# A change to a kernel

A Trainium2 kernel in Tile. Each change is traced through the code before it is run; then its result is given, and at the end why.

## The inputs

From the reference program:

~~~python
D_MODEL = 1024
BATCH = 1
SEQ = 512
DEPTH = 2
N_MIXERS = 2
N_A_LAYERS = (DEPTH + 1) // 2
N_B_LAYERS = DEPTH // 2
HG_EXPAND = 128
HG_HEADS = D_MODEL // HG_EXPAND
HG_KDIM = HG_EXPAND
HG_VDIM = D_MODEL // HG_HEADS
HG_CHUNK = 32
ATT_HEAD_DIM = 128
ATT_HEADS = D_MODEL // ATT_HEAD_DIM
DILATED_GROUPS = ((128, 1), (512, 4), (2048, 16))
N_GROUPS = len(DILATED_GROUPS)
ATT_QKV_COLS = N_GROUPS * 3 * ATT_HEADS * ATT_HEAD_DIM
ROPE_THETA = 500000.0
ROPE_DIM = ATT_HEAD_DIM // 4
D_FF = -(-(8 * D_MODEL) // (3 * 256)) * 256
NORM_EPS = 1e-6
kernel_name = 'hybrid_hgrn2_dilated_attn_block'
_drawn_inputs = setup_inputs
def setup_inputs(seed: int = 0) -> dict:
    key = jax.random.key(seed)
    ks = jax.random.split(key, 16)
    D = D_MODEL
    nrm = jax.random.normal
    x = nrm(ks[0], (BATCH, SEQ, D), jnp.float32)
    c = nrm(ks[1], (BATCH, D), jnp.float32)
    offset = jax.random.randint(ks[2], (BATCH, 1), 0, 1024, dtype=jnp.int32)
    positions = offset + jnp.arange(SEQ, dtype=jnp.int32)[None, :]
    ada_w = nrm(ks[3], (DEPTH, D, 6 * D), jnp.float32) * (0.5 * D ** -0.5)
    ada_b = nrm(ks[4], (DEPTH, 6 * D), jnp.float32) * 0.02
    norm_g = 1.0 + 0.05 * nrm(ks[5], (DEPTH, 4, D), jnp.float32)
    hgrn_w_in = nrm(ks[6], (N_A_LAYERS, D, 4 * D), jnp.float32) * D ** -0.5
    hgrn_lower_bounds = 1.0 + 0.5 * nrm(ks[7], (N_A_LAYERS, D), jnp.float32)
    hgrn_norm_g = 1.0 + 0.05 * nrm(ks[8], (N_A_LAYERS, D), jnp.float32)
    hgrn_w_out = nrm(ks[9], (N_A_LAYERS, D, D), jnp.float32) * D ** -0.5
    attn_w_in = nrm(ks[10], (N_B_LAYERS, D, ATT_QKV_COLS), jnp.float32) * D ** -0.5
    attn_w_out = nrm(ks[11], (N_B_LAYERS, D, D), jnp.float32) * D ** -0.5
    ffn_w_in = nrm(ks[12], (DEPTH, D, 2 * D_FF), jnp.float32) * D ** -0.5
    ffn_w_out = nrm(ks[13], (DEPTH, D_FF, D), jnp.float32) * D_FF ** -0.5
    return {'x': x, 'c': c, 'positions': positions, 'ada_w': ada_w, 'ada_b': ada_b,
            'norm_g': norm_g, 'hgrn_w_in': hgrn_w_in, 'hgrn_lower_bounds': hgrn_lower_bounds,
            'hgrn_norm_g': hgrn_norm_g, 'hgrn_w_out': hgrn_w_out, 'attn_w_in': attn_w_in,
            'attn_w_out': attn_w_out, 'ffn_w_in': ffn_w_in, 'ffn_w_out': ffn_w_out}
def setup_inputs(seed=0):
    import zlib
    import numpy as np
    out = dict(_drawn_inputs(seed))
    spreads = {}
    factors = {}
    for name, (base, spread) in spreads.items():
        noise = np.random.default_rng([zlib.crc32(name.encode()), seed]).standard_normal(out[name].shape)
        drawn = base * np.exp(spread * noise) if base else spread * noise
        out[name] = jnp.asarray(drawn.astype(out[name].dtype))
    for name, factor in factors.items():
        out[name] = (out[name] * factor).astype(out[name].dtype)
    return out
~~~

## The kernel

This version passes the check below. Parts that the changes do not touch are left out, as marked.

~~~python
from contextlib import ExitStack
import numpy as np
import concourse.bass as bass
import concourse.tile as tile
from concourse import mybir
from concourse.masks import make_identity
F32 = mybir.dt.float32
F32R = mybir.dt.float32r
I32 = mybir.dt.int32
AF = mybir.ActivationFunctionType
OP = mybir.AluOpType
AX = mybir.AxisListType
P = 128
S = 512
D = 1024
KT = D // P
NT = S // P
DFF = 2816
NF = DFF // P
NH = 8
EPS = 1e-6
NEG = -1e30
PRIO = 600
SCALE = 128 ** -0.5
TWO_PI = 2.0 * np.pi
C1 = 6.28125
C2 = float(np.float32(int((TWO_PI - C1) * 2 ** 21) / 2 ** 21))
C3 = float(np.float32(TWO_PI - C1 - C2))
MAGIC = 12582912.0
class Stream:
    def __init__(self, nc, pool, items, raws, parts):
        self.nc, self.pool, self.items, self.raws, self.parts = nc, pool, items, raws, parts
        self.loaded = 0
        self.done = 0
        self.raw = {}
        self.ready = []
        self.wpos = [i for i, it in enumerate(items) if it[0] == "w"]
        self.taken = 0
    def _load(self, i):
        kind, src = self.items[i][:2]
        t = self.pool.tile([P, 2048], F32, name=f"raw{i}", tag="raw", bufs=self.raws)
# ... lines 42 to 51 left out
    def load_next(self):
        self._load(self.loaded)
        self.loaded += 1
    def _fill(self):
        while self.loaded < len(self.items) and self.loaded < self.done + self.raws:
            self._load(self.loaded)
            self.loaded += 1
    def process_to(self, end):
        while self.done < end:
            self._fill()
            i = self.done
            kind = self.items[i][0]
            t = self.raw.pop(i)
            if kind == "w":
                hi = self.pool.tile([P, 2048], F32R, name=f"hi{i}", tag="hi", bufs=self.parts)
                lo = self.pool.tile([P, 2048], F32R, name=f"lo{i}", tag="lo", bufs=self.parts)
                n = 4 if self.taken == 0 and not self.ready else 1
                for k in range(n):
                    sl = slice(k * 2048 // n, (k + 1) * 2048 // n)
                    self.nc.scalar.copy(hi[:, sl], t[:, sl])
                    self.nc.vector.tensor_sub(lo[:, sl], t[:, sl], hi[:, sl].bitcast(F32))
                self.ready.append((hi, lo))
            else:
                self.items[i][2](t)
            self.done += 1
        self._fill()
    def take(self, ahead=None):
        ahead = self.parts - 1 if ahead is None else ahead
        k = min(self.taken + ahead, len(self.wpos) - 1)
        self.process_to(self.wpos[k] + 1)
        if k == len(self.wpos) - 1:
            self.process_to(len(self.items))
        self.taken += 1
        return self.ready.pop(0)
class Fillers:
    def __init__(self):
        self.at = {}
        self.n = 0
    def add(self, when, fn):
        self.at.setdefault(max(when, self.n), []).append(fn)
    def tick(self):
        for fn in self.at.pop(self.n, []):
            fn()
        self.n += 1
    def drain(self):
        while self.at:
            self.tick()
def block_kernel(tc, x, c, positions, ada_w, ada_b, norm_g, hgrn_w_in, lower, hgrn_norm_g, hgrn_w_out,
                 attn_w_in, attn_w_out, ffn_w_in, ffn_w_out, inv_freq, out):
    nc = tc.nc
    act, dve, pool, pe = nc.scalar, nc.vector, nc.gpsimd, nc.tensor
    x2, out2 = x[0], out[0]
    V4 = lambda t: t.rearrange("p (a b) -> p a b", a=4)
    with ExitStack() as ctx:
        base = ctx.enter_context(tc.tile_pool(name="base", bufs=1))
        wp = ctx.enter_context(tc.tile_pool(name="weights", bufs=1))
        psum = ctx.enter_context(tc.tile_pool(name="psum", bufs=1, space=bass.MemoryType.PSUM))
        dpool = ctx.enter_context(tc.tile_pool(name="scratch", bufs=1, space=bass.MemoryType.DRAM))
        uid = [0]
        def bank(tag):
            uid[0] += 1
            return psum.tile([P, 512], F32, name=f"ps_{tag}{uid[0]}", tag=tag, bufs={"mm": 4, "a": 2, "b": 2}[tag])
        def fresh(p, shape, tag, bufs=1, dt=F32):
            uid[0] += 1
            return p.tile(shape, dt, name=f"{tag}{uid[0]}", tag=tag, bufs=bufs)
        hx = ctx.enter_context(ExitStack())
        otp = hx.enter_context(tc.tile_pool(name="h_ot", bufs=1))
        pre = ctx.enter_context(ExitStack())
        sp = pre.enter_context(tc.tile_pool(name="start", bufs=1))
        pos_i = sp.tile([32, S], I32, name="pos_i")
        act.dma_start(pos_i, positions.broadcast_to((32, S)))
        invf = sp.tile([32, 1], F32, name="invf")
        act.dma_start(invf, inv_freq)
        rowsB = sp.tile([88, P], F32, name="rowsB")
        act.dma_start(rowsB[80:88, :], c.rearrange("o (k p) -> (o k) p", p=P))
        act.dma_start(rowsB[0:64, :], norm_g.rearrange("l v (k p) -> (l v k) p", p=P))
        act.dma_start(rowsB[64:72, :], hgrn_norm_g.rearrange("o (k p) -> (o k) p", p=P))
        act.dma_start(rowsB[72:80, :], lower.rearrange("o (k p) -> (o k) p", p=P))
        rowsA = sp.tile([96, P], F32, name="rowsA")
        act.dma_start(rowsA, ada_b.rearrange("l (v p) -> (l v) p", p=P))
        h = base.tile([P, NT, D], F32, name="h")
        for t in range(NT):
            nc.sync.dma_start(h[:, t], x2[t * P:(t + 1) * P, :])
        ident = base.tile([P, P], F32, name="ident")
        make_identity(nc, ident)
        ones = base.tile([P, P], F32, name="ones")
        pool.memset(ones, 1.0)
        expo = base.tile([P, 4], F32, name="expo")
        pool.memset(expo, -0.5)
        causal = base.tile([P, P], F32, name="causal")
        pool.affine_select(causal, ones, [[1, P]], OP.is_ge, 0.0, base=0, channel_multiplier=-1)
        epsb = base.tile([P, 1], F32, name="epsb")
        pool.memset(epsb, EPS)
        tb = bank("a")
        pe.transpose(tb[:, 0:88], rowsB, ident[0:88, 0:88])
        smallB = base.tile([P, 88], F32, name="smallB")
        dve.tensor_copy(smallB, tb[:, 0:88])
        ngc = lambda l, v: smallB[:, (l * 4 + v) * 8:(l * 4 + v + 1) * 8]
        hng = smallB[:, 64:72]
        ta = bank("a")
        pe.transpose(ta[:, 0:96], rowsA, ident[0:96, 0:96])
        adab = base.tile([P, 96], F32, name="adab")
        dve.tensor_copy(adab, ta[:, 0:96])
        abc = lambda l, v: adab[:, (l * 6 + v) * 8:(l * 6 + v + 1) * 8]
        cond = base.tile([P, 8], F32, name="cond")
        act.activation(cond, smallB[:, 80:88], AF.Sigmoid)
        dve.tensor_mul(cond, cond, smallB[:, 80:88])
        lbt = sp.tile([P, 4, 8], F32, name="lbt")
        low = smallB[:, 72:80]
        dve.tensor_sub(lbt[:, 0], low, low)
        act.activation(lbt[:, 1], lbt[:, 0], AF.Exp)
        dve.reciprocal(lbt[:, 2], lbt[:, 1])
        dve.tensor_mul(lbt[:, 2], lbt[:, 2], lbt[:, 1])
        lb = base.tile([P, 8], F32, name="lb")
        dve.tensor_sub(lb, lbt[:, 2], lbt[:, 2])
        omlb = base.tile([P, 8], F32, name="omlb")
        dve.tensor_scalar(omlb, lb, -1.0, 1.0, op0=OP.mult, op1=OP.add)
        cs = base.tile([32, 2, S], F32, name="cs")
        sgn = sp.tile([32, 1], F32, name="sgn")
        pool.affine_select(sgn, ones[0:32, 0:1], [[0, 1]], OP.is_ge, -1.0, base=-16, channel_multiplier=1)
        cols = base.tile([P, 8, 8], F32, name="cols")
        accs = {}
        gates = {}
        def ada_chunk(l, v, hf, kq):
            both = (l, v) in ((0, 2), (0, 4), (0, 3), (1, 2))
            def run(raw):
                if kq == 0:
                    accs[l, v, hf] = fresh(base, [P, 512], "acc", 2)
                a = accs[l, v, hf]
                r = V4(raw)
                for k in range(2 if both else 4):
                    kt = kq * 4 + k
                    sc = cond[:, kt:kt + 1]
                    if kt == 0:
                        dve.tensor_scalar(a, r[:, k], sc, None, op0=OP.mult)
                    else:
                        dve.scalar_tensor_tensor(a, r[:, k], sc, a, op0=OP.mult, op1=OP.add)
                if both:
                    for k in (2, 3):
                        pool.tensor_scalar(r[:, k], r[:, k], cond[:, kq * 4 + k:kq * 4 + k + 1], 0.0, op0=OP.mult, op1=OP.add)
                    pool.tensor_add(r[:, 2], r[:, 2], r[:, 3])
                    pool.tensor_add(a, a, r[:, 2])
# ... lines 194 to 196 left out
        def ada_item(l, v, hf, kq):
            src = ada_w[l, kq * 512:(kq + 1) * 512, v * D + hf * 512:v * D + (hf + 1) * 512]
            return ("ada", src.rearrange("(k p) n -> p k n", p=P), ada_chunk(l, v, hf, kq))
        def to_col(dst, rows, k):
            jk = fresh(base, [P, P], "diag", 1)
            dve.tensor_tensor_reduce(jk, rows[:, k * P:(k + 1) * P], ident, 1.0, 0.0, OP.mult, OP.add, dst)
        def col_done(l, v, sl):
            dst = cols[:, l * 4 + v - (1 if v > 2 else 0), sl]
            dve.tensor_add(dst, dst, abc(l, v)[:, sl])
            if v in (1, 4):
                dve.scalar_tensor_tensor(dst, dst, 1.0, ngc(l, 0 if v == 1 else 2)[:, sl], op0=OP.add, op1=OP.mult)
        def col_fin(l, v, hf):
            def run(_=None):
                a = accs.pop((l, v, hf))
                for k in range(4):
                    c = l * 4 + v - (1 if v > 2 else 0)
                    to_col(cols[:, c, hf * 4 + k:hf * 4 + k + 1], a, k)
                col_done(l, v, slice(hf * 4, hf * 4 + 4))
            return run
        def row_fin(l, v, hf):
            def run(raw):
                if hf == 0:
                    gates[l, v] = fresh(base, [P, D], "gate", 1)
                g = gates[l, v][:, hf * 512:(hf + 1) * 512]
                dve.tensor_add(g, accs.pop((l, v, hf)), raw[:, 0:512])
                dve.scalar_tensor_tensor(g, g, 1.0, raw[:, 512:D], op0=OP.add, op1=OP.mult)
            return run
        def fin_item(l, v, hf):
            if v not in (2, 5):
                return ("do", None, col_fin(l, v, hf))
            sl = slice(hf * 512, (hf + 1) * 512)
            b = ada_b[l:l + 1, v * D + hf * 512:v * D + (hf + 1) * 512].broadcast_to((P, 512))
            n = norm_g[l, v // 2 if v == 2 else 3:(2 if v == 2 else 4), sl].broadcast_to((P, 512))
            return ("rows", (b, n), row_fin(l, v, hf))
        def ada_seq(*vecs):
            res, last = [], None
            for l, v in vecs:
                for hf in range(2):
                    res.append([ada_item(l, v, hf, 0)])
                    res.append(([fin_item(*last)] if last else []) + [ada_item(l, v, hf, 1)])
                    last = (l, v, hf)
            return res + [[], [fin_item(*last)]]
        def win(w, c0, n=256):
            return ("w", w[:, c0:c0 + n].rearrange("(k p) n -> p k n", p=P))
        def wtok(w, kq, c0):
            return ("w", w[kq * 512:(kq + 1) * 512, c0:c0 + 512].rearrange("(k p) n -> p k n", p=P))
        def wrow(w, j):
            return ("w", w[j * 256:(j + 1) * 256, :].rearrange("(k p) n -> p k n", p=P))
        def weave(ws, others, first, every=1):
            res, o = [], list(others)
            for i, w in enumerate(ws):
                res.append(w)
                if i >= first and (i - first) % every == 0 and o:
                    res += o.pop(0)
            return res + [i for g in o for i in g]
        items = []
        W = hgrn_w_in[0]
        hg = []
        hg_v = [("w", W[q * 256:(q + 1) * 256, 2 * D:3 * D].rearrange("(k p) n -> p k n", p=P)) for q in range(4)]
        for p in range(4):
            hg += [win(W, D + p * 256), win(W, p * 256)]
        for p in range(4):
            hg.append(win(W, 3 * D + p * 256))
        hg_o = [wtok(hgrn_w_out[0], kq, hf * 512) for hf in range(2) for kq in range(2)]
        def ffn_ws(l):
            a = []
            for j in range(NF // 2):
                a += [win(ffn_w_in[l], j * 256), win(ffn_w_in[l], DFF + j * 256)]
            return a, [wrow(ffn_w_out[l], j) for j in range(NF // 2)]
        items += hg_v + weave(hg, ada_seq((0, 2), (0, 4), (0, 3)), 0)
        items += hg_o
        f0a, f0b = ffn_ws(0)
        items += weave(f0a + f0b[:6], ada_seq((0, 5), (1, 1), (1, 0), (1, 4), (1, 3)), 2) + f0b[6:]
        AW = attn_w_in[0]
        def av(g, hf):
            return [wtok(AW, kq, (g * 3 + 2) * D + hf * 512) for kq in range(2)]
        def aqk(g, hd):
            return ("w", tuple(AW[:, (g * 3 + k) * D + hd * P:(g * 3 + k) * D + (hd + 1) * P].rearrange(
                "(k p) n -> p k n", p=P) for k in range(2)))
        at = []
        order = []
        for hd in range(NH):
# ... lines 279 to 293 left out
        st = Stream(nc, wp, items, 2, 3)
        fl = Fillers()
        uh = base.tile([P, KT, S], F32R, name="uh")
        ul = base.tile([P, KT, S], F32R, name="ul")
        def split(hi, lo, src):
            act.copy(hi, src)
            dve.tensor_sub(lo, src, hi.bitcast(F32))
        def three(ps, ah, al, bh, bl, start, stop):
            pe.matmul(ps, ah, bh, start=start, stop=False)
            pe.matmul(ps, ah, bl, start=False, stop=False)
            pe.matmul(ps, al, bh, start=False, stop=stop)
        def block(whi, wlo, c0, width, ps=None, tok=slice(0, S)):
            ps = bank("mm") if ps is None else ps
            for kt in range(KT):
                a = kt * width + c0
                three(ps[:, tok], whi[:, a:a + P], wlo[:, a:a + P], uh[:, kt, tok], ul[:, kt, tok], kt == 0, kt == KT - 1)
            return ps
        def rstd_of(dst, ss, n, pl, k):
            v = fresh(pl, [P, k], "rv", 2)
            dve.tensor_scalar(v, ss, 1.0 / n, EPS, op0=OP.mult, op1=OP.add)
            pool.tensor_tensor(dst, v, expo[:, 0:k], op=OP.pow)
        def norm_rows(pl, t):
            xn = fresh(pl, [P, D], "xn", 2)
            ss = fresh(pl, [P, 1], "ss", 2)
            act.activation(xn, h[:, t], AF.Square, accum_out=ss)
            r = fresh(pl, [P, 1], "rr", 2)
            rstd_of(r, ss, D, pl, 1)
            dve.tensor_scalar(xn, h[:, t], r, None, op0=OP.mult)
            return xn
        def to_u(pl, t, xn, l, which):
            A = cols[:, l * 4 + (1 if which == 0 else 3)]
            B = cols[:, l * 4 + (0 if which == 0 else 2)]
            u = fresh(pl, [P, KT, P], "u", 1)
            tok = slice(t * P, (t + 1) * P)
            for q in range(2):
# ... lines 329 to 341 left out
                pool.tensor_sub(ul[:, q4, tok], u[:, q4], uh[:, q4, tok].bitcast(F32))
        def add_back(pl, t, ys, gate):
            ss = fresh(pl, [P, 2], "ss2", 2)
            yg = fresh(pl, [P, D], "yg", 2)
# ... lines 346 to 353 left out
            dve.scalar_tensor_tensor(h[:, t], yg, r, h[:, t], op0=OP.mult, op1=OP.add)
        def finish(pl, t, ys, gate, nxt):
            add_back(pl, t, ys, gate)
            if nxt is None:
                nc.sync.dma_start(out2[t * P:(t + 1) * P, :], h[:, t])
                return None
            return norm_rows(pl, t)
        late = []
        def end_turns():
            while late:
                late.pop(0)()
            turns.close()
        turns = ctx.enter_context(ExitStack())
        def tail(side, mm, gate, nxt):
            xns = {}
            uid[0] += 1
            pl = turns.enter_context(tc.tile_pool(name=f"turn{uid[0]}", bufs=1, side=side))
            def turn(t):
                to_u(pl, t, xns.pop(t), *nxt)
            for t in range(NT):
                ys, rest = mm(t)
                if nxt and t >= 2:
                    turn(t - 2)
                rest()
                with tc.high_priority(offset=PRIO):
                    xns[t] = finish(pl, t, ys, gate, nxt)
            if nxt:
                late.extend([lambda: turn(2), lambda: turn(3)])
        def mixer_out(oT, core, main, side, gate, nxt):
            aux = ExitStack()
            uid[0] += 1
            roll = aux.enter_context(tc.tile_pool(name=f"roll{uid[0]}", bufs=1, side=bass.opposite_side(side)))
            y0 = [bank("mm") for _ in range(NT)]
            for kq in range(2):
                whi, wlo = st.take()
                for k in range(4):
                    kt = kq * 4 + k
                    oh, ol = fresh(roll, [P, S], "oh", 2, F32R), fresh(roll, [P, S], "ol", 2, F32R)
                    split(oh, ol, oT[:, kt])
                    for t in range(NT):
                        tok = slice(t * P, (t + 1) * P)
                        w = slice(k * 512, (k + 1) * 512)
                        three(y0[t], oh[:, tok], ol[:, tok], whi[:, w], wlo[:, w], kt == 0, kt == 7)
                    fl.tick()
                if kq == 0:
                    fl.drain()
            core.close()
            pl = aux.enter_context(tc.tile_pool(name=f"wide{uid[0]}", bufs=1, side=bass.opposite_side(side)))
            oh = pl.tile([P, KT, S], F32R, name=f"ohall{uid[0]}")
            ol = pl.tile([P, KT, S], F32R, name=f"olall{uid[0]}")
            for kt in range(KT):
                split(oh[:, kt], ol[:, kt], oT[:, kt])
            main.close()
            ws = [st.take(), st.take(1)]
            def mm(t):
                y1 = bank("a" if t % 2 == 0 else "b")
                tok = slice(t * P, (t + 1) * P)
                def some(kts):
                    for kt in kts:
                        whi, wlo = ws[kt // 4]
                        w = slice((kt % 4) * 512, (kt % 4 + 1) * 512)
                        three(y1, oh[:, kt, tok], ol[:, kt, tok], whi[:, w], wlo[:, w], kt == 0, kt == 7)
                some(range(3))
                return [y0[t], y1], lambda: some(range(3, 8))
            tail(side, mm, gate, nxt)
            aux.close()
        def ffn(l, nxt, side):
            with ExitStack() as fx:
                mx = fx.enter_context(ExitStack())
                mp = mx.enter_context(tc.tile_pool(name=f"mid{l}", bufs=1, side=side))
                midt = mp.tile([P, NF, S], F32, name=f"mid{l}")
                mid = lambda f: midt[:, f]
                with tc.tile_pool(name=f"sg{l}", bufs=1, side=side) as sgp:
                    for j in range(NF // 2):
                        if j == 0:
                            ws = [st.take(), st.take(1)]
                            pss = [bank("mm") for _ in range(4)]
                            for th in range(2):
                                for i in range(4):
                                    if i in (1, 3) and th == 0:
                                        late.pop(0)()
                                    block(*ws[i // 2], (i % 2) * P, 256, pss[i], slice(th * 256, (th + 1) * 256))
                            end_turns()
                        else:
                            pss = []
                            for i in range(2):
                                w = st.take()
                                pss += [block(*w, k * P, 256) for k in range(2)]
                        for k in range(2):
                            sg = fresh(sgp, [P, S], "sg", 4)
                            act.activation(sg, pss[k], AF.Silu)
                            dve.tensor_mul(mid(2 * j + k), pss[2 + k], sg)
                fl.drain()
                roll = fx.enter_context(tc.tile_pool(name=f"roll{l}", bufs=1, side=bass.opposite_side(side)))
                y0 = [bank("mm") for _ in range(NT)]
                y1 = [bank("a"), bank("b"), bank("a"), bank("b")]
                parts = {}
                def part(f):
                    oh, ol = fresh(roll, [P, S], "oh", 5, F32R), fresh(roll, [P, S], "ol", 5, F32R)
                    split(oh, ol, mid(f))
                    parts[f] = (oh, ol)
                NJ = NF // 2
                part(0)
                part(1)
                def prods(t, f, w, k):
                    oh, ol = parts[f]
                    tok = slice(t * P, (t + 1) * P)
                    for n, y in ((0, y0[t]), (1, y1[t])):
                        a = slice(k * D + n * 512, k * D + (n + 1) * 512)
                        three(y, oh[:, tok], ol[:, tok], w[0][:, a], w[1][:, a], f == 0, f == NF - 1)
# ... lines 464 to 474 left out
                def mm(t):
                    def some(ks):
                        for k in ks:
                            prods(t, NF - 4 + k, ws[k // 2], k % 2)
                    some(range(2))
                    return [y0[t], y1[t]], lambda: some(range(2, 4))
                tail(side, mm, gates.pop((l, 5)), nxt)
        first = {}
        for q in range(4):
            for v in (1, 0):
                t = fresh(sp, [P, 2048], "first", 4)
                src = ada_w[0, :, v * D + q * 256:v * D + (q + 1) * 256]
                nc.sync.dma_start(t.rearrange("p (a b) -> p a b", a=KT), src.rearrange("(k p) n -> p k n", p=P))
                first[v, q] = t
            if q < 2:
                st.load_next()
        a0 = sp.tile([32, S], F32, name="a0")
        a1 = sp.tile([32, S], F32, name="a1")
        dve.tensor_copy(a0, pos_i)
        dve.tensor_scalar(a0, a0, invf, None, op0=OP.mult)
        dve.tensor_scalar(a1, a0, float(np.float32(1.0 / TWO_PI)), MAGIC, op0=OP.mult, op1=OP.add)
        dve.tensor_scalar(a1, a1, MAGIC, None, op0=OP.subtract)
        for cc in (C1, C2, C3):
            dve.scalar_tensor_tensor(a0, a1, -cc, a0, op0=OP.mult, op1=OP.add)
        dve.tensor_scalar(a0, a0, float(np.float32(3.1415925)), -float(np.float32(3.1415925)), op0=OP.min, op1=OP.max)
        act.activation(cs[:, 1], a0, AF.Sin)
        act.activation(a1, a0, AF.Sin, scale=0.5)
        dve.tensor_mul(a1, a1, a1)
        dve.tensor_scalar(cs[:, 0], a1, -2.0, 1.0, op0=OP.mult, op1=OP.add)
        dve.tensor_scalar(cs[:, 1], cs[:, 1], sgn, None, op0=OP.mult)
        xnT = otp.tile([P, KT, S], F32, name="xnT", tag="oT")
        for t in range(NT):
            xn = norm_rows(sp, t)
            for q in range(2):
                b = bank("a" if q == 0 else "b")
                for k in range(4):
                    pe.transpose(b[:, k * P:(k + 1) * P], xn[:, (q * 4 + k) * P:(q * 4 + k + 1) * P], ident)
                act.copy(xnT[:, q * 4:q * 4 + 4, t * P:(t + 1) * P], V4(b))
        vbanks = [[bank("mm") for _ in range(4)], [bank("a"), bank("a"), bank("b"), None]]
        vw = []
        def v_prod(ps, t, hf, kt, w):
            tok = slice(t * P, (t + 1) * P)
            c0 = (kt % 2) * D + hf * 512
            three(ps, uh[:, kt, tok], ul[:, kt, tok], w[0][:, c0:c0 + 512], w[1][:, c0:c0 + 512], kt == 0, kt == KT - 1)
        for q in range(4):
            sums = bank("b")
            for n, v in enumerate((1, 0)):
                r = first[v, q].rearrange("p (a b) -> p a b", a=KT)
                acc = fresh(sp, [P, 256], "facc", 2)
                for kt in range(KT):
                    if kt == 0:
                        dve.tensor_scalar(acc, r[:, kt], cond[:, kt:kt + 1], None, op0=OP.mult)
                    else:
                        dve.scalar_tensor_tensor(acc, r[:, kt], cond[:, kt:kt + 1], acc, op0=OP.mult, op1=OP.add)
                for j in range(2):
                    pe.matmul(sums[:, n * 2 + j:n * 2 + j + 1], acc[:, j * P:(j + 1) * P], ones[:, 0:1],
                              start=True, stop=True)
                sl = slice(2 * q, 2 * q + 2)
                dve.tensor_copy(cols[:, v, sl], sums[:, n * 2:n * 2 + 2])
                col_done(0, v, sl)
            for kt in (2 * q, 2 * q + 1):
                act.activation(uh[:, kt], xnT[:, kt], AF.Identity, bias=cols[:, 0, kt:kt + 1], scale=cols[:, 1, kt:kt + 1])
                dve.tensor_scalar(xnT[:, kt], xnT[:, kt], cols[:, 1, kt:kt + 1], cols[:, 0, kt:kt + 1],
                                  op0=OP.mult, op1=OP.add)
                dve.tensor_sub(ul[:, kt], xnT[:, kt], uh[:, kt].bitcast(F32))
            vw.append(st.take(1 if q < 3 else 0))
            for kt in (2 * q, 2 * q + 1):
                for hf in range(2):
                    for t in range(NT):
                        if vbanks[hf][t] is not None:
                            v_prod(vbanks[hf][t], t, hf, kt, vw[q])
        pre.close()
        oT = otp.tile([P, NH, S], F32, name="oT_h", tag="oT")
        cx = hx.enter_context(ExitStack())
        vp = cx.enter_context(tc.tile_pool(name="h_v", bufs=1))
        cp = cx.enter_context(tc.tile_pool(name="h_core", bufs=1))
        v_tok = vp.tile([P, NT, D], F32, name="v_tok")
        head = vp.tile([P, S], F32, name="head")
        pool.memset(head, 0.0)
        def tok_proj(dst, c0, view, ticks=()):
            ws = [st.take(), st.take(1)]
            for t in range(NT):
                ps = bank("mm")
                for kt in range(KT):
                    if kt == 4 and late:
                        late.pop(0)()
                    whi, wlo = ws[kt // 4]
                    w = slice((kt % 4) * 512, (kt % 4 + 1) * 512)
                    three(ps, view(uh[:, kt])[t], view(ul[:, kt])[t], whi[:, w], wlo[:, w], kt == 0, kt == KT - 1)
                act.copy(dst[:, t, c0:c0 + 512], ps)
                if t in ticks:
                    fl.tick()
        nat = lambda a: [a[:, t * P:(t + 1) * P] for t in range(NT)]
        res = lambda a: [a.rearrange("p (l r) -> p r l", r=4)[:, t] for t in range(NT)]
        for hf in range(2):
            for t in range(NT):
                if vbanks[hf][t] is None:
                    vbanks[hf][t] = bank("b")
                    for kt in range(KT):
                        v_prod(vbanks[hf][t], t, hf, kt, vw[kt // 2])
                act.copy(v_tok[:, t, hf * 512:(hf + 1) * 512], vbanks[hf][t])
        C16 = lambda a: a.rearrange("p (c t) -> p c t", t=32)
        B44 = lambda a: a.rearrange("p (b c t) -> p b c t", b=4, c=4)
        def head_prep(hd, T, K, Q):
            g = {}
            dve.tensor_scalar(T, T, omlb[:, hd:hd + 1], lb[:, hd:hd + 1], op0=OP.mult, op1=OP.add)
            dve.tensor_scalar(K, K, omlb[:, hd:hd + 1], None, op0=OP.mult)
            dve.tensor_copy(C16(head)[:, :, 0:1], C16(T)[:, :, 0:1])
            dve.tensor_scalar(C16(T)[:, :, 0:1], C16(T)[:, :, 0:1], 0.0, None, op0=OP.mult)
            bb = fresh(cp, [P, S], "bb", 1)
            dve.tensor_tensor_scan(bb, T, head, 0.0, op0=OP.mult, op1=OP.add)
            dec = fresh(cp, [P, 16], "dec", 2)
            dve.tensor_copy(dec, C16(bb)[:, :, 31])
            qd = fresh(cp, [P, S], "qd", 2)
            ki = fresh(cp, [P, S], "ki", 2)
            ke = T
            dve.reciprocal(ki, bb)
            dve.tensor_mul(ki, ki, K)
            dve.tensor_mul(qd, bb, Q)
            dve.tensor_tensor(C16(ke), C16(ki), dec.unsqueeze(2).broadcast_to((P, 16, 32)), op=OP.mult)
            d4 = dec.rearrange("p (b c) -> p b c", c=4)
            f = fresh(cp, [P, 4, 4], "fpre", 2)
            s = fresh(cp, [P, 4, 4], "fsuf", 2)
            tot = fresh(cp, [P, 4, 1], "ftot", 2)
            f64 = fresh(cp, [P, 4, 4], "f64", 2)
            dve.tensor_copy(f[:, :, 0:1], ones[:, 0:4].unsqueeze(2))
            dve.tensor_copy(f[:, :, 1:2], d4[:, :, 0:1])
            dve.tensor_mul(f[:, :, 2:3], d4[:, :, 0:1], d4[:, :, 1:2])
            dve.tensor_mul(f[:, :, 3:4], f[:, :, 2:3], d4[:, :, 2:3])
            dve.tensor_copy(s[:, :, 3:4], ones[:, 0:4].unsqueeze(2))
            dve.tensor_copy(s[:, :, 2:3], d4[:, :, 3:4])
            dve.tensor_mul(s[:, :, 1:2], d4[:, :, 2:3], d4[:, :, 3:4])
            dve.tensor_mul(s[:, :, 0:1], s[:, :, 1:2], d4[:, :, 1:2])
            dve.tensor_mul(tot, s[:, :, 0:1], d4[:, :, 0:1])
            dve.tensor_copy(f64, ones[:, 0:16].rearrange("p (b c) -> p b c", c=4))
            dve.tensor_copy(f64[:, :, 0:1], d4[:, :, 1:2])
            dve.tensor_copy(f64[:, :, 3:4], d4[:, :, 2:3])
            bc = lambda a: a.unsqueeze(3).broadcast_to((P, 4, a.shape[2], 32))
            q128 = fresh(cp, [P, S], "q128", 2)
            k128 = fresh(cp, [P, S], "k128", 2)
            m64 = fresh(cp, [P, S], "m64", 2)
            pool.tensor_tensor(B44(k128), B44(ke), bc(s), op=OP.mult)
            dve.tensor_tensor(B44(m64)[:, :, 0:2], B44(ke)[:, :, 0:2], bc(f64[:, :, 0:2]), op=OP.mult)
            dve.tensor_tensor(B44(m64)[:, :, 2:4], B44(qd)[:, :, 2:4], bc(f64[:, :, 2:4]), op=OP.mult)
            pool.tensor_tensor(B44(q128), B44(qd), bc(f), op=OP.mult)
            g.update(qd=qd, ki=ki, ke=ke, q128=q128, k128=k128, m64=m64, tot=tot, hd=hd)
            return g
        def core_a(g):
            a = bank("a")
            for b in range(NT):
                o = b * P
                qd, ki, ke, m64 = g["qd"], g["ki"], g["ke"], g["m64"]
                pe.matmul(a[:, o:o + P], ki[:, o:o + P], qd[:, o:o + P], start=True, stop=True)
                for s in (0, 64):
                    pe.matmul(a[s:s + 32, o + s + 32:o + s + 64], ke[:, o + s:o + s + 32],
                              qd[:, o + s + 32:o + s + 64], start=True, stop=True, tile_position=(0, s))
                pe.matmul(a[0:64, o + 64:o + P], m64[:, o:o + 64], m64[:, o + 64:o + P], start=True, stop=True,
                          tile_position=(0, 0))
            aT = fresh(cp, [P, NT, P], "aT", 2)
            dve.tensor_tensor(aT, V4(a), causal.unsqueeze(1).broadcast_to((P, NT, P)), op=OP.mult)
            g["aT"] = aT
            kb = bank("a")
            for b in range(NT - 1):
                pe.transpose(kb[:, b * P:(b + 1) * P], g["k128"][:, b * P:(b + 1) * P], ident)
            act.copy(g["k128"][:, 0:384], kb[:, 0:384])
        def core_b(g):
            hs = slice(g["hd"] * P, (g["hd"] + 1) * P)
            kv = bank("b")
            for b in range(NT - 1):
                pe.matmul(kv[:, b * P:(b + 1) * P], g["k128"][:, b * P:(b + 1) * P], v_tok[:, b, hs], start=True, stop=True)
            sts = fresh(cp, [P, 3, P], "state", 1)
            dve.tensor_copy(sts[:, 0], kv[:, 0:P])
            for b in (1, 2):
                dve.scalar_tensor_tensor(sts[:, b], sts[:, b - 1], g["tot"][:, b], kv[:, b * P:(b + 1) * P],
                                         op0=OP.mult, op1=OP.add)
            g["sts"] = sts
        def core_c(g):
            hd = g["hd"]
            hs = slice(hd * P, (hd + 1) * P)
            ob = bank("b")
            for b in range(NT):
                sl = slice(b * P, (b + 1) * P)
                pe.matmul(ob[:, sl], g["aT"][:, b], v_tok[:, b, hs], start=True, stop=b == 0)
                if b:
                    pe.matmul(ob[:, sl], g["q128"][:, sl], g["sts"][:, b - 1], start=False, stop=True)
            on = fresh(cp, [P, NT, P], "aT", 2).rearrange("p a b -> p (a b)")
            act.activation(on, ob, AF.Square)
            ss = fresh(cp, [P, 4], "oss", 2)
            dve.tensor_reduce(ss, V4(on), axis=AX.X, op=OP.add)
            r = fresh(cp, [P, 4], "orr", 2)
            rstd_of(r, ss, P, cp, 4)
            dve.tensor_tensor(V4(on), V4(ob), r.unsqueeze(2).broadcast_to((P, 4, P)), op=OP.mult)
            g["on"] = on
        def core_d(g):
            hd = g["hd"]
            tb = bank("a")
            for b in range(NT):
                pe.transpose(tb[:, b * P:(b + 1) * P], g["on"][:, b * P:(b + 1) * P], ident)
            act.activation(oT[:, hd], tb, AF.Copy, scale=hng[:, hd:hd + 1])
        fl.n = 0
        for p in range(4):
            tiles = []
            whi, wlo = st.take()
            for k in range(2):
                ps = block(whi, wlo, k * P, 256)
                T = fresh(cp, [P, S], "T", 4)
                K = fresh(cp, [P, S], "K", 2)
                act.activation(T, ps, AF.Sigmoid)
                act.activation(K, ps, AF.Sigmoid, scale=-1.0)
                tiles.append([T, K])
                fl.tick()
            whi, wlo = st.take()
            for k in range(2):
                ps = block(whi, wlo, k * P, 256)
                Q = fresh(cp, [P, S], "Q", 2)
                act.activation(Q, ps, AF.Sigmoid)
                dve.tensor_mul(Q, Q, ps)
                tiles[k].append(Q)
                if k == 1:
                    for i in range(2):
                        n = fl.n + i
                        g = {}
                        fl.add(n, lambda g=g, a=(2 * p + i, *tiles[i]): g.update(head_prep(*a)))
                        fl.add(n + 2, lambda g=g: core_a(g))
                        fl.add(n + 3, lambda g=g: core_b(g))
                        fl.add(n + 4, lambda g=g: core_c(g))
                        fl.add(n + 5, lambda g=g: core_d(g))
                fl.tick()
        for p in range(4):
            whi, wlo = st.take()
            for k in range(2):
                hd = 2 * p + k
                ps = block(whi, wlo, k * P, 256)
                sg = fresh(cp, [P, S], "Q", 2)
                act.activation(sg, ps, AF.Sigmoid)
                dve.tensor_mul(sg, sg, ps)
                fl.tick()
                dve.tensor_mul(oT[:, hd], oT[:, hd], sg)
        fl.drain()
        cx.close()
        mixer_out(oT, cx, hx, "left", gates.pop((0, 2)), (0, 1))
        ffn(0, (1, 0), "right")
        hx = ctx.enter_context(ExitStack())
        otp = hx.enter_context(tc.tile_pool(name="a_ot", bufs=1))
        oT = otp.tile([P, NH, S], F32, name="oT_a")
        cx = hx.enter_context(ExitStack())
        mk = cx.enter_context(tc.tile_pool(name="a_mk", bufs=1))
        maskN = mk.tile([P, 256], F32, name="maskN")
        maskR = mk.tile([P, 256], F32, name="maskR")
        tmpx = ExitStack()
        mt = tmpx.enter_context(tc.tile_pool(name="a_masks", bufs=1))
        zero = mt.tile([P, P], F32, name="zero")
        pool.memset(zero, 0.0)
        pool.affine_select(maskN[:, 0:P], zero, [[1, P]], OP.is_ge, NEG, base=0, channel_multiplier=-1)
        for m in (maskN, maskR):
            sl = slice(P, 256) if m is maskN else slice(0, P)
            pool.affine_select(m[:, sl], zero, [[-1, P]], OP.is_ge, NEG, base=0, channel_multiplier=1)
        lq = mt.tile([P, P], I32, name="lq")
        pool.iota(lq, [[1, P]], base=P, channel_multiplier=-1)
        dve.tensor_scalar(lq, lq, 3, None, op0=OP.bitwise_and)
        lqf = mt.tile([P, P], F32, name="lqf")
# ... lines 736 to 739 left out
        vp = cx.enter_context(tc.tile_pool(name="a_v", bufs=1))
        V = [vp.tile([P, NT, 512], F32, name=f"V{g}", tag=f"V{g}") for g in range(3)]
        L4 = lambda a: a.rearrange("p (l r) -> p r l", r=4)
        scr = dpool.tile([NH, 2, S, 2], F32, name="scr")
# ... lines 744 to 746 left out
        ap = cx.enter_context(tc.tile_pool(name="a_core", bufs=1))
        def qk_evac(ps, g, k):
            tl = fresh(ap, [P, S], "qk", 6)
            if g == 0:
# ... lines 751 to 814 left out
        def weights_of(own, other):
            M = fresh(ap, [P, NT], "wM", 2)
# ... lines 817 to 848 left out
        def flips_r(hd):
            st_ = heads[hd]
            st_["p1"] = flip(st_["PR"], range(4), 0)
            st_["p2"] = flip(st_["PR"], range(4), 1)
        def flips_n(hd):
            st_ = heads[hd]
            st_["p0"] = flip(st_["PN"], range(1, 4), 0)
            st_["pn"] = flip(st_["PN"], range(4), 1)
# ... lines 857 to 875 left out
        fl.n = 0
# ... lines 877 to 899 left out
_INS = ['x', 'c', 'positions', 'ada_w', 'ada_b', 'norm_g', 'hgrn_w_in', 'hgrn_lower_bounds', 'hgrn_norm_g',
        'hgrn_w_out', 'attn_w_in', 'attn_w_out', 'ffn_w_in', 'ffn_w_out']
TC_ARGS = dict(schedule_with_timeline_sim=True)
_OUTS = [((1, S, D), 'float32')]
def _inv_freq():
    f = (500000.0 ** (-np.arange(0, 32, 2, dtype=np.float64) / 32)).astype(np.float32)
    return np.concatenate([f, f]).reshape(32, 1)
def kernel(**inputs):
# ... lines 908 to 915 left out
    for name, a in arrays.items():
        args.append(nc.dram_tensor(name, a.shape, mybir.dt.from_np(a.dtype), kind="ExternalInput").ap())
    for i, (shape, dtype) in enumerate(_OUTS):
        args.append(nc.dram_tensor(f"out_{i}_dram", shape, mybir.dt.from_np(np.dtype(dtype)), kind="ExternalOutput").ap())
# ... lines 920 to 924 left out
~~~

## The check

Each version is built for the chip and then run in the instruction-level simulator with its race detector on. The run must end, and the outputs must be finite and agree with the reference within bounds. A version can fail by a data race, a semaphore race, a deadlock, NaN or inf, wrong values, a read of memory that it has not written, or a refusal by the build. The simulator fills memory that was never written with NaN and refuses most reads of bytes that still belong to an earlier tile. Tile gives a tile its slot at its first write; tiles of one tag take their slots in the order in which the code first writes them, while other ready work may be reordered; a deadlock over slots is found when the kernel is built. The race detector takes semaphore waits and drains, with what follows from them, as order. Queue order serves between TensorE's matmuls and transposes, except in the row-tile case below; on another engine it does not order a compute instruction's write after an earlier compute instruction's read, whatever the distance. It also counts as data races, when nothing orders them, two engines on one PSUM bank and 32-partition quadrant, reads included; two matmuls from different row tiles of one tiling mode into one bank and quadrant; and two Pool instructions in which different Q7 cores both read or both write the same 16 partitions, the cores being counted from each operand's start partition. A wait on an engine's compute instruction covers its earlier compute instructions. Most reads of SBUF or PSUM bytes last written under another tensor's name are refused, padding included.

## Change 1, to the kernel above

~~~diff
--- before.py
+++ after.py
@@ -69,7 +69,8 @@
                 for k in range(n):
                     sl = slice(k * 2048 // n, (k + 1) * 2048 // n)
                     self.nc.scalar.copy(hi[:, sl], t[:, sl])
-                    self.nc.vector.tensor_sub(lo[:, sl], t[:, sl], hi[:, sl].bitcast(F32))
+                    sub = self.nc.gpsimd if len(self.items[i]) > 2 else self.nc.vector
+                    sub.tensor_sub(lo[:, sl], t[:, sl], hi[:, sl].bitcast(F32))
                 self.ready.append((hi, lo))
             else:
                 self.items[i][2](t)
@@ -118,16 +119,12 @@
         otp = hx.enter_context(tc.tile_pool(name="h_ot", bufs=1))
         pre = ctx.enter_context(ExitStack())
         sp = pre.enter_context(tc.tile_pool(name="start", bufs=1))
-        pos_i = sp.tile([32, S], I32, name="pos_i")
-        act.dma_start(pos_i, positions.broadcast_to((32, S)))
-        invf = sp.tile([32, 1], F32, name="invf")
-        act.dma_start(invf, inv_freq)
         rowsB = sp.tile([88, P], F32, name="rowsB")
+        rowsA = sp.tile([96, P], F32, name="rowsA")
         act.dma_start(rowsB[80:88, :], c.rearrange("o (k p) -> (o k) p", p=P))
         act.dma_start(rowsB[0:64, :], norm_g.rearrange("l v (k p) -> (l v k) p", p=P))
         act.dma_start(rowsB[64:72, :], hgrn_norm_g.rearrange("o (k p) -> (o k) p", p=P))
         act.dma_start(rowsB[72:80, :], lower.rearrange("o (k p) -> (o k) p", p=P))
-        rowsA = sp.tile([96, P], F32, name="rowsA")
         act.dma_start(rowsA, ada_b.rearrange("l (v p) -> (l v) p", p=P))
         h = base.tile([P, NT, D], F32, name="h")
         for t in range(NT):
@@ -156,19 +153,7 @@
         cond = base.tile([P, 8], F32, name="cond")
         act.activation(cond, smallB[:, 80:88], AF.Sigmoid)
         dve.tensor_mul(cond, cond, smallB[:, 80:88])
-        lbt = sp.tile([P, 4, 8], F32, name="lbt")
-        low = smallB[:, 72:80]
-        dve.tensor_sub(lbt[:, 0], low, low)
-        act.activation(lbt[:, 1], lbt[:, 0], AF.Exp)
-        dve.reciprocal(lbt[:, 2], lbt[:, 1])
-        dve.tensor_mul(lbt[:, 2], lbt[:, 2], lbt[:, 1])
-        lb = base.tile([P, 8], F32, name="lb")
-        dve.tensor_sub(lb, lbt[:, 2], lbt[:, 2])
-        omlb = base.tile([P, 8], F32, name="omlb")
-        dve.tensor_scalar(omlb, lb, -1.0, 1.0, op0=OP.mult, op1=OP.add)
         cs = base.tile([32, 2, S], F32, name="cs")
-        sgn = sp.tile([32, 1], F32, name="sgn")
-        pool.affine_select(sgn, ones[0:32, 0:1], [[0, 1]], OP.is_ge, -1.0, base=-16, channel_multiplier=1)
         cols = base.tile([P, 8, 8], F32, name="cols")
         accs = {}
         gates = {}
@@ -252,11 +237,12 @@
         items = []
         W = hgrn_w_in[0]
         hg = []
-        hg_v = [("w", W[q * 256:(q + 1) * 256, 2 * D:3 * D].rearrange("(k p) n -> p k n", p=P)) for q in range(4)]
+        hg_v = [("w", W[q * 256:(q + 1) * 256, 2 * D:3 * D].rearrange("(k p) n -> p k n", p=P)) + (() if q == 0 else (0,)) for q in range(4)]
         for p in range(4):
             hg += [win(W, D + p * 256), win(W, p * 256)]
-        for p in range(4):
-            hg.append(win(W, 3 * D + p * 256))
+            if p:
+                hg.append(win(W, 3 * D + (p - 1) * 256))
+        hg.append(win(W, 3 * D + 3 * 256))
         hg_o = [wtok(hgrn_w_out[0], kq, hf * 512) for hf in range(2) for kq in range(2)]
         def ffn_ws(l):
             a = []
@@ -417,6 +403,27 @@
                 return [y0[t], y1], lambda: some(range(3, 8))
             tail(side, mm, gate, nxt)
             aux.close()
+        def rotary(pl):
+            pos_i = pl.tile([32, S], I32, name="pos_i")
+            invf = pl.tile([32, 1], F32, name="invf")
+            sgn = pl.tile([32, 1], F32, name="sgn")
+            pool.affine_select(sgn, ones[0:32, 0:1], [[0, 1]], OP.is_ge, -1.0, base=-16, channel_multiplier=1)
+            act.dma_start(pos_i, positions.broadcast_to((32, S)))
+            act.dma_start(invf, inv_freq)
+            a0 = pl.tile([32, S], F32, name="a0")
+            a1 = pl.tile([32, S], F32, name="a1")
+            dve.tensor_copy(a0, pos_i)
+            dve.tensor_scalar(a0, a0, invf, None, op0=OP.mult)
+            dve.tensor_scalar(a1, a0, float(np.float32(1.0 / TWO_PI)), MAGIC, op0=OP.mult, op1=OP.add)
+            dve.tensor_scalar(a1, a1, MAGIC, None, op0=OP.subtract)
+            for cc in (C1, C2, C3):
+                dve.scalar_tensor_tensor(a0, a1, -cc, a0, op0=OP.mult, op1=OP.add)
+            dve.tensor_scalar(a0, a0, float(np.float32(3.1415925)), -float(np.float32(3.1415925)), op0=OP.min, op1=OP.max)
+            act.activation(cs[:, 1], a0, AF.Sin)
+            act.activation(a1, a0, AF.Sin, scale=0.5)
+            dve.tensor_mul(a1, a1, a1)
+            dve.tensor_scalar(cs[:, 0], a1, -2.0, 1.0, op0=OP.mult, op1=OP.add)
+            dve.tensor_scalar(cs[:, 1], cs[:, 1], sgn, None, op0=OP.mult)
         def ffn(l, nxt, side):
             with ExitStack() as fx:
                 mx = fx.enter_context(ExitStack())
@@ -425,6 +432,8 @@
                 mid = lambda f: midt[:, f]
                 with tc.tile_pool(name=f"sg{l}", bufs=1, side=side) as sgp:
                     for j in range(NF // 2):
+                        if j == 2 and l == 0:
+                            rotary(sgp)
                         if j == 0:
                             ws = [st.take(), st.take(1)]
                             pss = [bank("mm") for _ in range(4)]
@@ -488,20 +497,6 @@
                 first[v, q] = t
             if q < 2:
                 st.load_next()
-        a0 = sp.tile([32, S], F32, name="a0")
-        a1 = sp.tile([32, S], F32, name="a1")
-        dve.tensor_copy(a0, pos_i)
-        dve.tensor_scalar(a0, a0, invf, None, op0=OP.mult)
-        dve.tensor_scalar(a1, a0, float(np.float32(1.0 / TWO_PI)), MAGIC, op0=OP.mult, op1=OP.add)
-        dve.tensor_scalar(a1, a1, MAGIC, None, op0=OP.subtract)
-        for cc in (C1, C2, C3):
-            dve.scalar_tensor_tensor(a0, a1, -cc, a0, op0=OP.mult, op1=OP.add)
-        dve.tensor_scalar(a0, a0, float(np.float32(3.1415925)), -float(np.float32(3.1415925)), op0=OP.min, op1=OP.max)
-        act.activation(cs[:, 1], a0, AF.Sin)
-        act.activation(a1, a0, AF.Sin, scale=0.5)
-        dve.tensor_mul(a1, a1, a1)
-        dve.tensor_scalar(cs[:, 0], a1, -2.0, 1.0, op0=OP.mult, op1=OP.add)
-        dve.tensor_scalar(cs[:, 1], cs[:, 1], sgn, None, op0=OP.mult)
         xnT = otp.tile([P, KT, S], F32, name="xnT", tag="oT")
         for t in range(NT):
             xn = norm_rows(sp, t)
@@ -516,7 +511,7 @@
             tok = slice(t * P, (t + 1) * P)
             c0 = (kt % 2) * D + hf * 512
             three(ps, uh[:, kt, tok], ul[:, kt, tok], w[0][:, c0:c0 + 512], w[1][:, c0:c0 + 512], kt == 0, kt == KT - 1)
-        for q in range(4):
+        def quarter(q):
             sums = bank("b")
             for n, v in enumerate((1, 0)):
                 r = first[v, q].rearrange("p (a b) -> p a b", a=KT)
@@ -536,13 +531,29 @@
                 act.activation(uh[:, kt], xnT[:, kt], AF.Identity, bias=cols[:, 0, kt:kt + 1], scale=cols[:, 1, kt:kt + 1])
                 dve.tensor_scalar(xnT[:, kt], xnT[:, kt], cols[:, 1, kt:kt + 1], cols[:, 0, kt:kt + 1],
                                   op0=OP.mult, op1=OP.add)
-                dve.tensor_sub(ul[:, kt], xnT[:, kt], uh[:, kt].bitcast(F32))
-            vw.append(st.take(1 if q < 3 else 0))
+                (dve if q == 0 else pool).tensor_sub(ul[:, kt], xnT[:, kt], uh[:, kt].bitcast(F32))
+        vw.append(st.take(1))
+        quarter(0)
+        for q in range(4):
             for kt in (2 * q, 2 * q + 1):
                 for hf in range(2):
                     for t in range(NT):
                         if vbanks[hf][t] is not None:
                             v_prod(vbanks[hf][t], t, hf, kt, vw[q])
+                if kt % 2 == 0 and q < 3:
+                    quarter(q + 1)
+            if q < 3:
+                vw.append(st.take(1 if q < 2 else 0))
+        lbt = sp.tile([P, 4, 8], F32, name="lbt")
+        low = smallB[:, 72:80]
+        dve.tensor_sub(lbt[:, 0], low, low)
+        tc.keep_in_program_order(act.activation(lbt[:, 1], lbt[:, 0], AF.Exp))
+        dve.reciprocal(lbt[:, 2], lbt[:, 1])
+        dve.tensor_mul(lbt[:, 2], lbt[:, 2], lbt[:, 1])
+        lb = base.tile([P, 8], F32, name="lb")
+        dve.tensor_sub(lb, lbt[:, 2], lbt[:, 2])
+        omlb = base.tile([P, 8], F32, name="omlb")
+        dve.tensor_scalar(omlb, lb, -1.0, 1.0, op0=OP.mult, op1=OP.add)
         pre.close()
         oT = otp.tile([P, NH, S], F32, name="oT_h", tag="oT")
         cx = hx.enter_context(ExitStack())
@@ -577,8 +588,8 @@
         B44 = lambda a: a.rearrange("p (b c t) -> p b c t", b=4, c=4)
         def head_prep(hd, T, K, Q):
             g = {}
-            dve.tensor_scalar(T, T, omlb[:, hd:hd + 1], lb[:, hd:hd + 1], op0=OP.mult, op1=OP.add)
-            dve.tensor_scalar(K, K, omlb[:, hd:hd + 1], None, op0=OP.mult)
+            act.activation(T, T, AF.Identity, scale=omlb[:, hd:hd + 1], bias=lb[:, hd:hd + 1])
+            act.activation(K, K, AF.Copy, scale=omlb[:, hd:hd + 1])
             dve.tensor_copy(C16(head)[:, :, 0:1], C16(T)[:, :, 0:1])
             dve.tensor_scalar(C16(T)[:, :, 0:1], C16(T)[:, :, 0:1], 0.0, None, op0=OP.mult)
             bb = fresh(cp, [P, S], "bb", 1)
@@ -658,9 +669,9 @@
                 if b:
                     pe.matmul(ob[:, sl], g["q128"][:, sl], g["sts"][:, b - 1], start=False, stop=True)
             on = fresh(cp, [P, NT, P], "aT", 2).rearrange("p a b -> p (a b)")
-            act.activation(on, ob, AF.Square)
             ss = fresh(cp, [P, 4], "oss", 2)
-            dve.tensor_reduce(ss, V4(on), axis=AX.X, op=OP.add)
+            for b in range(NT):
+                act.activation(V4(on)[:, b], V4(ob)[:, b], AF.Square, accum_out=ss[:, b:b + 1])
             r = fresh(cp, [P, 4], "orr", 2)
             rstd_of(r, ss, P, cp, 4)
             dve.tensor_tensor(V4(on), V4(ob), r.unsqueeze(2).broadcast_to((P, 4, P)), op=OP.mult)
@@ -671,13 +682,30 @@
             for b in range(NT):
                 pe.transpose(tb[:, b * P:(b + 1) * P], g["on"][:, b * P:(b + 1) * P], ident)
             act.activation(oT[:, hd], tb, AF.Copy, scale=hng[:, hd:hd + 1])
+        def gate_pair(p):
+            sgs = []
+            whi, wlo = st.take()
+            for k in range(2):
+                ps = block(whi, wlo, k * P, 256)
+                sg = fresh(vp, [P, S], "Q", 2)
+                act.activation(sg, ps, AF.Sigmoid)
+                dve.tensor_mul(sg, sg, ps)
+                if p < 3:
+                    dve.tensor_mul(oT[:, 2 * p + k], oT[:, 2 * p + k], sg)
+                sgs.append(sg)
+                fl.tick()
+            if p == 3:
+                fl.drain()
+                for k in range(2):
+                    dve.tensor_mul(oT[:, 2 * p + k], oT[:, 2 * p + k], sgs[k])
+        LAG = 3
         fl.n = 0
         for p in range(4):
             tiles = []
             whi, wlo = st.take()
             for k in range(2):
                 ps = block(whi, wlo, k * P, 256)
-                T = fresh(cp, [P, S], "T", 4)
+                T = fresh(cp, [P, S], "T", 3)
                 K = fresh(cp, [P, S], "K", 2)
                 act.activation(T, ps, AF.Sigmoid)
                 act.activation(K, ps, AF.Sigmoid, scale=-1.0)
@@ -686,7 +714,7 @@
             whi, wlo = st.take()
             for k in range(2):
                 ps = block(whi, wlo, k * P, 256)
-                Q = fresh(cp, [P, S], "Q", 2)
+                Q = fresh(vp, [P, S], "Q", 2)
                 act.activation(Q, ps, AF.Sigmoid)
                 dve.tensor_mul(Q, Q, ps)
                 tiles[k].append(Q)
@@ -695,22 +723,14 @@
                         n = fl.n + i
                         g = {}
                         fl.add(n, lambda g=g, a=(2 * p + i, *tiles[i]): g.update(head_prep(*a)))
-                        fl.add(n + 2, lambda g=g: core_a(g))
-                        fl.add(n + 3, lambda g=g: core_b(g))
-                        fl.add(n + 4, lambda g=g: core_c(g))
-                        fl.add(n + 5, lambda g=g: core_d(g))
+                        fl.add(n + LAG, lambda g=g: core_a(g))
+                        fl.add(n + LAG + 1, lambda g=g: core_b(g))
+                        fl.add(n + LAG + 2, lambda g=g: core_c(g))
+                        fl.add(n + LAG + 3, lambda g=g: core_d(g))
                 fl.tick()
-        for p in range(4):
-            whi, wlo = st.take()
-            for k in range(2):
-                hd = 2 * p + k
-                ps = block(whi, wlo, k * P, 256)
-                sg = fresh(cp, [P, S], "Q", 2)
-                act.activation(sg, ps, AF.Sigmoid)
-                dve.tensor_mul(sg, sg, ps)
-                fl.tick()
-                dve.tensor_mul(oT[:, hd], oT[:, hd], sg)
-        fl.drain()
+            if p:
+                gate_pair(p - 1)
+        gate_pair(3)
         cx.close()
         mixer_out(oT, cx, hx, "left", gates.pop((0, 2)), (0, 1))
         ffn(0, (1, 0), "right")
~~~

### Trace

1. The diff, in order.
   - `process_to`: `lo` is computed on GpSimd when an item has more than two entries. It touches tags `raw`, `hi`, `lo`.
   - Start: `pos_i`, `invf`, `sgn` leave `sp`; `rowsA` is named earlier. `lbt`, `lb`, `omlb` move to after the V products.
   - Items: `hg_v` for q = 1..3 gets a third entry; gate weights are interleaved as f0 q0, f1 q1 g0, f2 q2 g1, f3 q3 g2, g3.
   - `rotary(pl)` is new and is called from `ffn(0)` at j = 2 on `sgp`; it writes `cs`.
   - `quarter(q)` replaces the loop body, with `ul` on Pool for q > 0 and takes moved.
   - `head_prep`: the T and K affines go to ScalarE. `core_c`: four Squares with `accum_out`.
   - `gate_pair` is new: tag `Q` in `vp`, a multiply into `oT`, ticks. `T` goes from 4 to 3 slots; `LAG = 3`.

2. Stream. Does the third tuple entry disturb anything? `kind = self.items[i][0]` still gives "w", and the printed part of `_load` reads `self.items[i][:2]`. GpSimd gets SBUF operands only (`lo`, `t`, `hi`), and the output dtype F32R is the one that `to_u` already gives `pool.tensor_sub`. The rest of `_load` is left out.

3. Weight order against takes. The p loop takes f, q at p = 0. At p = 1 it takes f1, q1 and then `gate_pair(0)` takes g0; p = 2 takes f2, q2, g1; p = 3 takes f3, q3, g2; then g3. That matches the new `hg` list item for item.

4. Quarters. Is `uh` written before `v_prod` reads it? `quarter(0)` precedes q = 0 and writes kt 0, 1. `quarter(1)` is issued after kt = 0 and writes kt 2, 3, which are read at q = 1. `quarter(3)` is issued in q = 2 and writes kt 6, 7. `vw[q]` exists: one take before the loop, and one after each of q = 0, 1, 2. The `ones` matmul targets `bank("b")`, with one b bank held by `vbanks[1][2]` and the other rotating through the four `sums`. Each `sums` is last read by `dve.tensor_copy` in its own quarter, so it frees before the next needs it.

5. `lb` and `omlb`. Both are written before `pre.close()` and are read in `head_prep`. `smallB[:, 72:80]` was written at the start. `lbt` is read only inside the same lines. `tc.keep_in_program_order` is a builder call whose behaviour is not shown.

6. `rotary`. `cs` is now written in `ffn(0)`, and attention, its user, comes later in the code. `pos_i`, `invf`, `sgn`, `a0` and `a1` all get a write before their first read, and `ones` is in `base`. The space growth is about 6 KiB per partition in `sgp`; the total cannot be formed from the printed lines.

7. `head_prep` and `core_c` operands. `AF.Identity` with per-partition `scale` and `bias`, and `AF.Copy` with a per-partition scale, are forms used elsewhere. `ss[:, b:b + 1]` for b = 0..3 fills all four columns before `rstd_of` reads them.

8. Ticks, by hand. `tick` runs `self.at.pop(self.n, [])` and then adds 1.
   - p = 0: the f blocks run ticks 0 and 1, and Q k = 0 runs tick 2. At Q k = 1 `fl.n` is 3. Head 0 gets prep 3, a 6, b 7, c 8, d 9; head 1 gets prep 4, a 7, b 8, c 9, d 10. Tick 3 runs; `fl.n` = 4. `if p:` skips the gate.
   - p = 1: f runs ticks 4 and 5, Q k = 0 runs tick 6. At `fl.n` = 7 head 2 gets prep 7, a 10, b 11, c 12, d 13; head 3 gets prep 8 up to d 14. Tick 7 runs; `fl.n` = 8. `gate_pair(0)` follows.

9. T with three slots. T3 is first written at `fl.n` = 5, while T0's last readers (`ke` in `core_a`) come at tick 6. Is it a cycle? `core_a` of head 0 needs `qd`, `ki`, `ke`, `m64` from prep at tick 3 and an "a" bank; none comes from T3. That ready work may be scheduled ahead of the waiting activation, so no cycle appears. T4 at n = 10 needs T1, freed at tick 7. T7 at n = 17 needs T4, freed at tick 16 (head 4 is prepared at 13).

10. `q128` with two slots. Head 2's is written at tick 7, while head 0's is read in `core_c` at tick 8. `core_c` of head 0 needs `aT`, `v_tok`, `sts` and a "b" bank, not head 2's prep. Reordering resolves this one too. Tag `Q` in `vp`: at n = 8 the third-last Q (head 2) was consumed by prep at tick 7, and at n = 9 head 3's was consumed at tick 8. No cycle.

11. `oT`. Does each multiply follow that head's `core_d`? The lines in `gate_pair` are `dve.tensor_mul(oT[:, 2 * p + k], oT[:, 2 * p + k], sg)` for p < 3, and only afterwards `fl.tick()`.
    - `gate_pair(0)`, k = 0: `fl.n` = 8. Ticks up to 7 have run. Head 0's `core_d` sits at 9. The multiply of `oT[:, 0]` is traced first.
    - k = 1: tick 8 has run and `fl.n` = 9; head 1's `core_d` sits at 10. The multiply of `oT[:, 1]` is traced first as well.
    - `gate_pair(1)`: p = 2 starts at 10 and ends with `fl.n` = 14. Head 2's d at 13 has run; head 3's d at 14 runs in k = 0's tick, before the multiply at 15. In order.
    - `gate_pair(2)`: p = 3 runs ticks 16 to 19, and its additions at 19 leave heads 4 and 5 (d at 19 and 20) ahead of the multiplies at 20 and 21. In order.
    - `gate_pair(3)` drains before its multiplies. In order.
    So only heads 0 and 1 are early, because p = 0 has no gate pair to supply two more ticks.

12. What do those two multiplies read? `oT` is `otp.tile(..., name="oT_h", tag="oT")`. Its only writers in this phase are the gate multiplies and `act.activation(oT[:, hd], tb, AF.Copy, ...)` in `core_d`. No memset exists. The multiply is therefore the first access of `oT_h`. `otp` has `bufs=1`, and tag `oT` was last `xnT`, fully written by `quarter`. The bytes at `oT[:, 0]` still hold `xnT[:, 0]`.

13. Can scheduling save it? Dependencies follow the traced order, so `core_d` of head 0 is a later write of the bytes that the multiply reads and writes, and it must stay behind it. The old loop ran `fl.tick()` before its multiply, with far more ticks gone by; neither holds here.

14. Weighing. The stale read in `gate_pair(0)` is certain on every schedule. Values would also be wrong (heads 0 and 1 end without their gate), but the read of `oT_h` bytes last written under `xnT` is met first and is refused. The slot inversions of steps 9 and 10 resolve by reordering, and the space sum remains an open build question. The forecast is a refused read of another tile's data at the first gate multiply.

Verdict before the run: it reads memory that it has not written, or goes out of bounds (chance of passing: 3 in 100).

### Result

The version read memory that it had not written, or went out of bounds.

~~~text
RuntimeError: Attempt to read data for sbuf tensor oT_h_564 (id: 71) accessed memory that's potentially conflicting with
  - xnT_132 (line 500, 
~~~

## Trying a fix

Steps 11 and 12 found this: the message, cut after "line 500,", names `oT_h_564` over `xnT_132`, the pair of step 12. A repair must place the multiplies of heads 0 and 1 behind `core_d` at ticks 9 and 10; a one-tick deferral keeps `LAG` and the interleaving.

~~~diff
--- before.py
+++ after.py
@@ -692,5 +692,5 @@
                 dve.tensor_mul(sg, sg, ps)
                 if p < 3:
-                    dve.tensor_mul(oT[:, 2 * p + k], oT[:, 2 * p + k], sg)
+                    fl.add(fl.n + 1, lambda o=oT[:, 2 * p + k], s=sg: dve.tensor_mul(o, o, s))
                 sgs.append(sg)
                 fl.tick()
~~~

Heads 0 and 1 are now multiplied in ticks 9 and 10, appended behind their `core_d`; later gates land at 15, 16, 21 and 22, all in order. Each `sg` lives longer, but its tag's slot is wanted at 12, 13, 18, 19, 22 and 23, always after the multiply that frees it. The inversions on `T` and `q128`, the moved quarters and the space for `rotary` remain risks that the refused read may have hidden. Chance of passing: 82 in 100.

The patched version passed the check.

The pass confirms that the one-tick deferral orders every gate multiply for p < 3 behind its `core_d`, with `LAG`, three `T` slots and the interleaving kept; the patched version was not run on a chip. It cures the fault. It gives up one tick on each multiply for p < 3, heads 2 to 5 included, which were already in order, and holds each `sg` that much longer.

## Why change 1 failed

The deciding rule comes from the check: most reads of SBUF or PSUM bytes last written under another tensor's name are refused, this multiply's included. The passing kernel was protected because it ran all gate multiplies after the four head pairs, each after a tick.

A chip would be harmed: `core_d` later overwrites the early product, leaving heads 0 and 1 ungated.

The trace in hindsight. The forecast before the run was right, by the right cause; steps 11 and 12 decided it and hold on a recount.

The refused read came from the simulator, so change 1 had already been built. It could therefore not have hidden a lack of space (step 6) or a deadlock over the slots of steps 9 and 10, as the text before the patch feared. The pass settles the builder call of step 5 as well. With `LAG = 3` kept, the patched version still has both inversions: T3 is first written at `fl.n` = 5 while `core_a` of head 0 runs in tick 6, and head 2's `q128` comes in tick 7 while `core_c` of head 0 comes in tick 8. Step 2 left part of `_load` open.

To carry over. When work is moved ahead between deferred callbacks, compare for every iteration, the first and the last included, the tick at which the producer callback runs with the counter where the consumer is traced. Changing a lag by one tick need not close the gap if the consumer is traced before that tick runs.
